# A change to a kernel

A Trainium2 kernel in raw Bass. Each change is traced through the code before it is run; then its result is given, and at the end why.

## The inputs

From the reference program:

~~~python
D_MODEL = 1024
BATCH = 1
SEQ = 256
DEPTH = 2
N_MIXERS = 2
PLE_DIM = 256
FFN_HIDDEN = ((8 * D_MODEL // 3 + 255) // 256) * 256
DA_HEADS = 8
DA_HEAD_DIM = D_MODEL // (2 * DA_HEADS)
Q_BLOCK = 128
NA_HEADS = 16
NA_HEAD_DIM = D_MODEL // NA_HEADS
GRID_W = 64
NA_KR = 8
NA_KC = 16
NORM_EPS = 1e-6
SUBLN_EPS = 1e-5
N_EVEN = (DEPTH + 1) // 2
N_ODD = DEPTH // 2
HEAD_DIM = 64
CONV_W = 3
A_W = D_MODEL // 2
B_W = D_MODEL - A_W
POOL_WINDOWS = (2, 4, 8, 16)
N_POOL = len(POOL_WINDOWS)
POOL_G = B_W // N_POOL
EV_IN_W = 3 * A_W + B_W
MIX_W = A_W + B_W
H_FOX = D_MODEL // (2 * HEAD_DIM)
H_MOBA = D_MODEL // (2 * HEAD_DIM)
H_ATT = H_FOX + H_MOBA
ATT_W = H_ATT * HEAD_DIM
OD_IN_W = 3 * ATT_W + H_FOX
ATTN_SCALE = HEAD_DIM ** -0.5
FOX_Q_BLOCK = 128
MOBA_BLOCK = 256
MOBA_TOPK = 3
MOBA_Q_CHUNK = 32
T5_BUCKETS = 32
T5_MAX_DIST = 128
FORGET_BIAS_INIT = 2.0
D_FF = 2816
RMS_EPS = 1e-6
_drawn_inputs = setup_inputs
def setup_inputs(seed=0):
    out = dict(first_inputs(seed))
    for name, value in second_inputs(seed + 1).items():
        if name != "x":
            out[name + "_2"] = value
    return out
def setup_inputs(seed=0):
    import zlib
    import numpy as np
    out = dict(_drawn_inputs(seed))
    spreads = {}
    factors = {'norm_ple': 5.121,
     'da_lambda_k1': 8.0,
     'da_lambda_q2': 8.0,
     'na_b_qkv': 3.552,
     'ffn_conv_b_2': 7.629}
    for name, (base, spread) in spreads.items():
        noise = np.random.default_rng([zlib.crc32(name.encode()), seed]).standard_normal(out[name].shape)
        drawn = base * np.exp(spread * noise) if base else spread * noise
        out[name] = jnp.asarray(drawn.astype(out[name].dtype))
    for name, factor in factors.items():
        out[name] = (out[name] * factor).astype(out[name].dtype)
    return out
~~~

## The kernel

This version passes the check below. Parts that the changes do not touch are left out, as marked.

~~~python
from contextlib import ExitStack
import numpy as np
import concourse.bass as bass
from concourse import mybir
F32 = mybir.dt.float32
F32R = mybir.dt.float32r
ALU = mybir.AluOpType
ACT = mybir.ActivationFunctionType
X = mybir.AxisListType.X
P = 128
D = 1024
S = 256
KT = D // P
TT = S // P
FFN = 2816
FT = FFN // P
HEADS = 16
PAIRS = HEADS // 2
DH = 64
# ... lines 20 to 25 left out
RING = 3
# ... lines 27 to 30 left out
COL_CONV = (32, 32 + 3 * FT)
COL_CONVB = (32 + 6 * FT, 32 + 7 * FT)
COL_SUBLN = 32 + 8 * FT
# ... lines 34 to 38 left out
def make_plan():
    plan = []
    for layer in (0, 1):
        plan += [(f"v{layer}", "T", 4), (f"qk{layer}", "F", 8), (f"wo{layer}", "G", 4),
                 (f"ffn{layer}", "F", FT), (f"down{layer}", "D", 12),
                 (f"proj{layer}", "G", 1), (f"gate{layer}", "F", 4)]
    plan += [("ev", "F", 8), ("evout", "G", 4), ("ffn2", "F", FT), ("down2", "D", 12),
             ("v3", "T", 4), ("f3", "F", 1), ("qk3", "F", 8), ("wo3", "G", 4),
             ("ffn3", "F", FT), ("down3", "T", FT // 2)]
# ... lines 48 to 58 left out
def width(c):
    for name, kind, n in PLAN:
        if START[name] <= c < START[name] + n:
            if name == "f3":
                return KT * F_W
            return 256 * D_TILES[(c - START[name]) % 3] if kind == "D" else CHUNK
# ... lines 65 to 77 left out
UNITS = 2 * PAIRS
SC_BASE = (0, UNITS, 2 * UNITS)
TR_BASE = (0, PAIRS, PAIRS + UNITS)
PV_BASE = (0, PAIRS, 2 * PAIRS)
STEPS = 2 * (8 + 4)
# ... lines 83 to 93 left out
GATE_BANKS = (7, 0, 1, 7)
EV_BANKS = (2, 3, 5, 0, 2, 3, 5, 2)
EV_FREE = (0, 0, 0, 0, 1, 2, 3, 5)
EVOUT_BANKS = (0, 1, 6, 7)
F3_BANK = 6
WIDE = ("ffn0", "ffn1", "ffn2", "ffn3", "down0", "down1", "down2", "down3")
FFN_BANKS = (((5, 6), (0, 1), (2, 3)), ((5, 6), (0, 1), (2, 3)), ((2, 3), (0, 1), (5, 6)),
             ((5, 6), (0, 1), (2, 3)))
DOWN_BANKS = ((0, 2, 5, 0), (0, 2, 5, 0), (0, 5, 2, 0))
def mixer_kernel(nc, w, cols, consts, evconst, out):
    with ExitStack() as ctx:
        def sb(name, shape, dt=F32, c=ctx):
            return c.enter_context(nc.sbuf_tensor(name, shape, dt))
        def sem(name):
            return ctx.enter_context(nc.semaphore(name))
        raw = sb("raw", [P, RING, CHUNK])
        whi = sb("whi", [P, RING, CHUNK], F32R)
        wlo = sb("wlo", [P, RING, CHUNK], F32R)
        h = sb("h", [P, KT, S])
        with ExitStack() as c:
            xs = [sb(f"x{i}", [P, KT, 2, S], F32R, c) for i in range(2)]
        with ExitStack() as c:
            spare = [sb(f"spare{i}", [P, KT, 2, S], F32, c) for i in range(2)]
        ctx.enter_context(nc.sbuf_tensor("x_region", [P, 2 * KT * 2 * S], F32))
        with ExitStack() as c:
            nab = sb("nab", [P, HEADS, TT * NEAR], F32, c)
            nmask = sb("nmask", [P, TT * NEAR], F32, c)
        with ExitStack() as c:
            t5b = sb("t5b", [P, 8, 384], F32, c)
            fkey = sb("fkey", [P, 8, S], F32, c)
        with ExitStack() as c:
            dist = sb("dist", [P, TT * S], F32, c)
            onrm = sb("onrm", [P, TT, P], F32, c)
            osq = sb("osq", [P, TT, P], F32, c)
        ctx.enter_context(nc.sbuf_tensor("bias_region", [P, HEADS * 6 * GRID_W], F32))
        with ExitStack() as c:
            hid = sb("hid", [P, FT, 2, S], F32R, c)
            gu = sb("gu", [P, RING, 2, S], F32, c)
            acc = sb("acc", [P, RING, S], F32, c)
        with ExitStack() as c:
# ... lines 134 to 140 stand in the diff
        vbias = prob[:, 2:4, :].rearrange("p a b -> p (a b)")
        with ExitStack() as c:
            z = sb("z", [P, 12, S], F32, c)
            pool = sb("pool", [P, 3, 4, 16 + S], F32, c)
            cval = sb("cval", [P, 4, S], F32, c)
# ... lines 146 to 152 stand in the diff
        rst = sb("rst", [P, S])
        ones = sb("ones", [P, P])
        col = sb("col", [P, NCOLS])
        gcol = sb("gcol", [P, 88])
        gmid = sb("gmid", [P, KT])
        gsc = sb("gsc", [P, KT])
        cst = sb("cst", [P, NCONST])
        lamv = sb("lamv", [P, 4, DH])
        tiny = sb("tiny", [P, 16])
        nmax = sb("nmax", [P, UNITS, TT])
        sums = sb("sums", [P, UNITS, TT])
        rsum = sb("rsum", [P, UNITS, TT])
        ostat = sb("ostat", [P, 3, PAIRS, TT])
        half = sb("half", [P, 16])
        fquery = sb("fquery", [P, TT, 8])
        fsum = sb("fsum", [P, 8])
        ps = ctx.enter_context(nc.psum_tensor("ps", [P, 8, 512], F32))
        x0_in = [sem(f"x0_in{p}") for p in range(4)]
        w0_in = [sem(f"w0_in{a}") for a in range(4)]
        w1_in = [sem(f"w1_in{a}") for a in range(2)]
        first_x = sem("first_x")
        piece_hi = sem("piece_hi")
        xg_ok = sem("xg_ok")
        first_hi = sem("first_hi")
        first_lo = sem("first_lo")
        w_in = [sem(f"w_in{i}") for i in range(RING)]
        w_hi = sem("w_hi")
        w_lo = sem("w_lo")
        w_used = sem("w_used")
        part_out = sem("part_out")
        gcol_in = sem("gcol_in")
        gmid_ok = sem("gmid_ok")
        dist_in = sem("dist_in")
        const_in = sem("const_in")
        lam_in = sem("lam_in")
        vbias_in = sem("vbias_in")
        p_in = sem("p_in")
        p_hi = sem("p_hi")
        p_lo = sem("p_lo")
        nab_in = sem("nab_in")
# ... lines 193 to 233 left out
        probT_ok = sem("probT_ok")
        pv_out = sem("pv_out")
# ... lines 236 to 271 left out
        def bank(b):
            return ps[:, b, :]
# ... lines 274 to 291 left out
        def scaled_pair(p):
            return probT[:, p % 2, :].rearrange("p (k t) -> p k t", k=2)
        def p_parts(layer):
            b = other(f"ple{layer}")
            return spare[1 - XBUF[f"ple{layer}"]][:, 2, :, :], b[:, 0:2, 0, :], b[:, 0:2, 1, :]
        def chunk_sources(name, i):
            W = w[name]
            if name == "f3":
                r = W.rearrange("(k p) n -> p k n", p=P)
                return [r[:, 0:4, :], r[:, 4:8, :]]
            if KIND[name] == "D":
                g, part = i // 3, i % 3
                row, n = 8 * P * part, D_TILES[part]
                r = W[row:row + P * n, 256 * g:256 * (g + 1)].rearrange("(k p) n -> p k n", p=P)
                return [r[:, 0:n // 2, :], r[:, n // 2:n, :]]
            if KIND[name] == "F":
                if name[:2] == "qk":
                    col0 = P * qk_tile(name, i)
                else:
                    col0 = 256 * (EV_ORDER[i] if name == "ev" else i)
                r = W[:, col0:col0 + 256].rearrange("(k p) n -> p k n", p=P)
                return [r[:, 0:4, :], r[:, 4:8, :]]
            row = 256 * (EVOUT_ORDER[i] if name in ("evout", "wo3") else i)
            r = W[row:row + 256, :].rearrange("(k p) n -> p k n", p=P)
            return [r[:, 0:1, :], r[:, 1:2, :]]
        def x_source(p):
            return w["x"][2 * p * P:(2 * p + 2) * P, :].rearrange("(k p) t -> p k t", p=P)
        def first_piece(t, q):
            if q < 4:
                return t[:, 0, 512 * q:512 * (q + 1)]
            return t[:, 1, D * (q - 4):D * (q - 3)]
        def chunk_slots(name, i):
            c = START[name] + i
            if KIND[name] in "TG":
                return [slot2(raw, c)[:, a:a + 1, :] for a in range(2)]
            s8 = slot8(raw, c, F_W if name == "f3" else 256)
            n = D_TILES[i % 3] if KIND[name] == "D" else KT
            return [s8[:, 0:n // 2, :], s8[:, n // 2:n, :]]
        EV_ORDER = (6, 7, 2, 3, 4, 5, 0, 1)
        EVOUT_ORDER = (2, 3, 0, 1)
        def qk_tile(name, i):
# ... lines 333 to 338 stand in the diff
            return (turn, jj - n) if jj >= n else (turn - 1, jj - n + RING)
        def ffn_chunks(engine, body):
            for jj in range(RING):
                body(0, jj)
            with engine.Fori(1, FT // RING) as turn:
                for jj in range(RING):
                    body(turn, jj)
            body(FT // RING, 0)
        gfin = spare[0][:, 0:2, :, :].rearrange("p a b t -> p (a b t)")
        def fsq(q):
            return spare[0][:, 4 + q, :, :].rearrange("p b t -> p (b t)")
        def hg_part(q):
            return spare[1][:, q, :, :].rearrange("p b t -> p (b t)")
        def y_part(q):
            return spare[1][:, 4 + q, :, :].rearrange("p b t -> p (b t)")
        def final_rstd(t):
            return fsum[:, 6 + t:7 + t]
        def gu_gate(i):
            return gu[:, i % RING, :, :].rearrange("p a b -> p (a b)")
        block = ctx.enter_context(nc.Block())
        @block.sync
        def _(sp):
            def load_x(p):
                sp.dma_start(h[:, 2 * p:2 * p + 2, :], x_source(p)).then_inc(x0_in[p], 16)
            def load_chunk(name, i):
                src, dst = chunk_sources(name, i), chunk_slots(name, i)
                c = START[name] + i
                for a in range(2):
                    sp.dma_start(dst[a], src[a]).then_inc(w_in[c % RING], 16)
            src, dst = chunk_sources("v0", 0), chunk_slots("v0", 0)
            for a in range(4):
                cs = slice((a % 2) * 512, (a % 2 + 1) * 512)
                sp.dma_start(dst[a // 2][:, :, cs], src[a // 2][:, :, cs]).then_inc(w0_in[a], 16)
            load_x(1)
            src, dst = chunk_sources("v0", 1), chunk_slots("v0", 1)
            for a in range(2):
                sp.dma_start(dst[a], src[a]).then_inc(w1_in[a], 16)
            load_x(2)
            load_x(3)
            load_chunk("v0", 2)
# ... lines 379 to 413 left out
        def _(gp):
# ... lines 415 to 423 left out
            nc.gpsimd.tensor_scalar(gsc[:], fin, D ** -0.5, None, ALU.mult).then_inc(gmid_ok, 1)
# ... lines 425 to 444 left out
            for layer in range(2):
                if layer == 0:
                    for j in range(PAIRS):
# ... lines 448 to 506 left out
        def _(ac):
# ... lines 508 to 512 left out
            def split(c, turn=0):
# ... lines 514 to 519 left out
                nc.scalar.copy(whi[:, c % RING, 0:n], raw[:, c % RING, 0:n]).then_inc(w_hi, 1)
            def split_first(q):
                ac.wait_ge(w0_in[q] if q < 4 else w1_in[q - 4], 16)
                nc.scalar.copy(first_piece(whi, q), first_piece(raw, q)
                               ).then_inc(w_hi if q in (3, 5) else first_hi, 1)
            def split_third():
                ac.wait_ge(w_in[2], 32)
                for kk in range(2):
                    nc.scalar.copy(slot2(whi, 2)[:, kk, :], slot2(raw, 2)[:, kk, :]
# ... lines 529 to 532 left out
            def split_p(layer):
                praw, phi, _ = p_parts(layer)
                ac.wait_ge(p_in, 16 * (layer + 1))
                nc.scalar.copy(phi, praw).then_inc(p_hi, 1)
# ... lines 537 to 542 left out
            def take_x(name, p):
                h_ready(name, p)
                if name == "mix1":
# ... lines 546 to 549 left out
                    nc.scalar.copy(xs[XBUF[name]][:, 2 * p:2 * p + 2, 0, :],
# ... lines 551 to 555 left out
            def squares(name, p):
# ... lines 557 to 564 left out
                nc.scalar.activation(square_tile(p), hpair(p), ACT.Square, scale=D ** -0.5
# ... lines 566 to 573 left out
                ins.then_inc(xg_ok, 1)
            def scaled_hi(a, p0):
                for p in range(p0, p0 + 2):
                    ac.wait_ge(xn_ok, 4 * a + p + 1)
                    nc.scalar.copy(xs[N_BUF][:, 2 * p:2 * p + 2, 0, :], scaled_pair(p)
                                   ).then_inc(xn_hi, 1)
            def copy_out(name, i):
                c, at = START[name] + i, qk_tile(name, i)
                ac.wait_ge(w_used, c + 1)
                scale = 0.125 if i % 2 == 0 else 1.0
                if name == "qk0":
                    dst = qkT[:, at:at + 2, :].rearrange("p f t -> p (f t)")
                    nc.scalar.activation(dst, bank(QK_BANKS[i % RING]), ACT.Copy, scale=scale
                                         ).then_inc(copied, 1)
                    return
                b0 = 2 * (i % 2)
                if name == "qk3":
                    nc.scalar.activation(qkT[:, at:at + 2, :], ps[:, b0:b0 + 2, S:2 * S], ACT.Copy,
                                         scale=scale).then_inc(qk_half, 1)
                    return
                if i == 0:
                    ac.wait_ge(cst_ok, 1)
                for f in range(2):
                    ins = nc.scalar.activation(qkT[:, at + f, :], bank(b0 + f)[:, S:2 * S],
                                               ACT.Identity, bias=pcol(COL_BQK + at + f),
                                               scale=scale)
                ins.then_inc(qk_half, 1)
            def attention(a):
                base, units = SC_BASE[a], UNITS
                qk, wo, _ = ATTENTIONS[a]
                ob = xs[O_BUF]
                def exps(u):
                    ac.wait_ge(max_ok, base + u + 1)
                    for t in range(TT):
                        off, n = span(a, t)
                        ins = nc.scalar.activation(prob[:, u % 4, off:off + n],
                                                   prob[:, u % 4, off:off + n], ACT.Exp,
                                                   bias=nmax[:, u, t:t + 1],
                                                   accum_out=sums[:, u, t:t + 1])
                    ins.then_inc(exp_ok, 1)
# ... lines 614 to 623 stand in the diff
                        ins = nc.scalar.activation(osq[:, t, :], bank(7)[:, t * P:(t + 1) * P],
                                                   ACT.Square, accum_out=ostat[:, 0, j, t:t + 1])
                    ins.then_inc(o_sq, 1)
                def take_o(j):
                    if a == 0:
                        if j == 0:
                            ac.wait_ge(cst_ok, 1)
                        ac.wait_ge(o_tr, j + 1)
                        nc.scalar.activation(ob[:, j, 0, :], bank(7)[:, S:2 * S], ACT.Copy,
                                             scale=pcol(COL_SUBLN)).then_inc(mix_hi, 1)
                    else:
                        ac.wait_ge(pv_out, PV_BASE[a] + j + 1)
                        nc.scalar.copy(ob[:, pair_at(a, j), 0, :], bank(7)[:, 0:S]
                                       ).then_inc(mix_hi, 1)
                for s in range(STEPS):
                    j = (s - 4) // 2
                    if s % 2 == 0:
                        if a == 0 and s >= 8:
                            take_o(j - 2)
                        if a and 0 <= j - 1 < PAIRS:
                            take_T(2 * j - 1)
                        if 0 <= j < PAIRS:
                            exps(2 * j)
                        if a == 0 and 0 <= j - 1 < PAIRS:
# ... lines 648 to 656 stand in the diff
                            take_T(2 * j)
                        if s < 16:
                            copy_out(qk, s // 2)
                        if s < STEPS - 3:
                            split(START[qk] + s // 2 + RING)
                    if s == (STEPS - 2 if a else STEPS - 3):
                        split(last(wo) - 1 + RING)
            def ffn(layer):
                name = f"ffn{layer}"
                conv = layer >= 2
                c0, base = START[name], FT * layer
                def value(jj):
                    return acc[:, jj:jj + 1, :] if conv else gu[:, jj:jj + 1, 0, :]
                def hi(turn, jj):
                    j = RING * turn + jj
                    ac.wait_ge(mul_ok, base + 1 + j)
                    nc.scalar.copy(hid[:, bass.ds(j, 1), 0, :], value(jj)).then_inc(hid_hi, 1)
                def silu(turn, jj):
                    j = RING * turn + jj
                    if conv:
                        ac.wait_ge(conv_ok, FT * (layer - 2) + 1 + j)
                        at = acc[:, jj, :]
                    else:
                        ac.wait_ge(gu_ok, base + 1 + j)
                        at = gu[:, jj, 0, :]
                    nc.scalar.activation(at, at, ACT.Silu).then_inc(silu_ok, 1)
                def chunk(turn, jj):
                    j = RING * turn + jj
                    one, two, three = (earlier(turn, jj, n) for n in (1, 2, 3))
                    b0 = FFN_BANKS[layer][jj][0]
                    if conv:
                        ac.wait_ge(w_used, c0 + 1 + j)
                        if three:
                            ac.wait_ge(mul_ok, base + 1 + three[1] + RING * three[0])
                        nc.scalar.copy(gu[:, jj, :, :], ps[:, b0:b0 + 2, S:2 * S]
                                       ).then_inc(part_ok, 1)
                        split(c0 + jj + RING, turn)
                        ac.wait_ge(gu_ok, base + 1 + j)
                        if three:
# ... lines 696 to 708 left out
                    nc.scalar.copy(gu[:, jj, :, :], ps[:, b0:b0 + 2, S:2 * S]
# ... lines 710 to 715 left out
                if conv:
                    silu(FT // RING, 0)
                    hi(FT // RING - 1, RING - 1)
                hi(FT // RING, 0)
# ... lines 720 to 724 left out
            def final():
                for q in range(4):
# ... lines 727 to 730 left out
                    nc.scalar.activation(fsq(q), bank(q), ACT.Square, scale=D ** -0.5,
# ... lines 732 to 740 left out
            nc.scalar.copy(sums[:, 0, :], ones[:, 0:TT])
# ... lines 742 to 812 left out
            nc.scalar.copy(eb[:, 0:4, 0, :], ya[:]).then_inc(mix_hi, 1)
# ... lines 814 to 841 left out
        def _(ve):
# ... lines 843 to 855 left out
            def half_split(c, part):
                ve.wait_ge(w_hi, c + 1)
                n = width(c) // 2
                cs = slice(part * n, (part + 1) * n)
# ... lines 860 to 863 left out
            def split_first(q):
                if q < 2:
                    ve.wait_ge(piece_hi, q + 1)
                elif q in (3, 5):
# ... lines 868 to 890 left out
            def lo_x(name, p):
                n, x = NORM[name], xs[XBUF[name]]
                if name == "mix1":
                    pair = slice(2 * p, 2 * p + 2)
# ... lines 895 to 1025 left out
            def lambdas():
                ve.wait_ge(lam_in, 16)
                for i in range(2):
                    ins = nc.vector.tensor_tensor_reduce(
                        out=onrm[:, 0, i * DH:(i + 1) * DH], in0=lamv[:, 2 * i, :],
# ... lines 1031 to 1062 left out
            def attention(a):
# ... lines 1064 to 1068 left out
                def bias_max(u):
# ... lines 1070 to 1073 left out
                    elif u >= 4:
# ... lines 1075 to 1082 left out
                    elif a == 1:
# ... lines 1084 to 1103 left out
                    if a < 2:
                        rows = near(pr) if a else pr.rearrange("p (t k) -> p t k", t=TT)
                        ins = nc.vector.tensor_reduce(nmax[:, u, :], rows, X, ALU.max, negate=True)
# ... lines 1107 to 1143 left out
                    ve.wait_ge(o_rstd, j + 1)
                    if j:
                        ve.wait_ge(o_tr, j)
                    for t in range(TT):
                        ins = nc.vector.tensor_scalar(onrm[:, t, :], bank(7)[:, t * P:(t + 1) * P],
                                                      ostat[:, 2, j, t:t + 1], None, ALU.mult)
                    ins.then_inc(o_norm, 1)
                def lo_out(j):
                    ve.wait_ge(mix_hi, MIX_BASE[wo] + j + 1)
                    if a == 0:
                        ins = nc.vector.scalar_tensor_tensor(
                            out=ob[:, j, 1, :], in0=bank(7)[:, S:2 * S], scalar=pcol(COL_SUBLN),
                            in1=ob[:, j, 0, :].bitcast(F32), op0=ALU.mult, op1=ALU.subtract)
                    else:
                        at = pair_at(a, j)
                        ins = nc.vector.tensor_tensor(ob[:, at, 1, :], bank(7)[:, 0:S],
                                                      ob[:, at, 0, :].bitcast(F32), ALU.subtract)
                    ins.then_inc(mix_lo, 1)
                if a == 1:
                    ve.wait_ge(v_ok, 4 * a + 4)
                    nc.vector.memset(prob[:, :, NEAR:S], 0.0)
                if a == 0:
                    ve.wait_ge(lam_exp, 1)
                    link(nc.vector.tensor_tensor(tiny[:, 5:6], tiny[:, 3:4], tiny[:, 2:3],
                                                 ALU.subtract))
                    link(nc.vector.tensor_scalar(tiny[:, 4:5], tiny[:, 5:6], -LAM_INIT, None,
                                                 ALU.add))
                def add_halves(i):
                    ve.wait_ge(qk_half, 8 * (a - 1) + i + 1)
                    at, b0 = qk_tile(qk, i), 2 * (i % 2)
                    dst = qkT[:, at:at + 2, :]
                    nc.vector.scalar_tensor_tensor(
                        out=dst, in0=ps[:, b0:b0 + 2, 0:S], scalar=0.125 if i % 2 == 0 else 1.0,
                        in1=dst, op0=ALU.mult, op1=ALU.add).then_inc(copied, 1)
                for s in range(STEPS):
                    j = (s - 4) // 2
                    if s % 2 == 0:
                        if 0 <= j < PAIRS:
                            bias_max(2 * j)
# ... lines 1183 to 1194 stand in the diff
                        add_halves(s // 2)
                        if s > 1:
                            half_split(START[qk] + s // 2 - 1 + RING, 1)
                    elif 3 <= s < STEPS - 1:
                        split(START[qk] + s // 2 - 1 + RING)
                    if a == 0 and 0 <= j < PAIRS:
                        normalise(2 * j)
                        normalise(2 * j + 1)
                    if a == 0 and 0 <= j - 1 < PAIRS:
                        norm_o(j - 1)
            def ffn(layer):
                name = f"ffn{layer}"
                conv = layer >= 2
                c0, base = START[name], FT * layer
                def value(jj):
                    return acc[:, jj:jj + 1, :] if conv else gu[:, jj:jj + 1, 0, :]
                def lo(turn, jj):
                    j = RING * turn + jj
                    ve.wait_ge(hid_hi, base + 1 + j)
                    nc.vector.tensor_tensor(hid[:, bass.ds(j, 1), 1, :], value(jj),
                                            hid[:, bass.ds(j, 1), 0, :].bitcast(F32), ALU.subtract
                                            ).then_inc(hid_lo, 1)
                def mul(turn, jj):
                    j = RING * turn + jj
                    ve.wait_ge(silu_ok, base + 1 + j)
                    at = acc[:, jj, :] if conv else gu[:, jj, 0, :]
                    nc.vector.tensor_tensor(at, at, gu[:, jj, 1, :], ALU.mult).then_inc(mul_ok, 1)
                def taps(turn, jj):
                    j = RING * turn + jj
                    def tap(i):
                        return col[:, bass.ds(COL_CONV[layer - 2] + i + 3 * j, 1)]
                    a, n = acc[:, jj, :], FT * (layer - 2) + 1 + j
                    ve.wait_ge(conv_a, n)
                    nc.vector.scalar_tensor_tensor(
                        out=a[:, 1:S], in0=gu[:, jj, 0, 0:S - 1], scalar=tap(1),
                        in1=a[:, 1:S], op0=ALU.mult, op1=ALU.add).then_inc(conv_b, 1)
                    ve.wait_ge(conv_b, n)
                    nc.vector.scalar_tensor_tensor(
                        out=a[:, 2:S], in0=gu[:, jj, 0, 0:S - 2], scalar=tap(0),
                        in1=a[:, 2:S], op0=ALU.mult, op1=ALU.add).then_inc(conv_ok, 1)
                def chunk(turn, jj):
# ... lines 1236 to 1239 left out
                    n = FT * layer + 1 + j
# ... lines 1241 to 1267 left out
                if conv:
                    taps(FT // RING, 0)
                mul(FT // RING, 0)
                lo(FT // RING - 1, RING - 1)
                lo(FT // RING, 0)
# ... lines 1273 to 1474 left out
        def _(pe):
# ... lines 1476 to 1511 left out
            def f_both(b, c, x, ready):
                hi, lo = slot8(whi, c), slot8(wlo, c)
                pe.wait_ge(w_lo, c + 1)
                for k in range(KT):
                    ready(k)
                    for f in range(2):
                        cs = slice(f * P, (f + 1) * P)
# ... lines 1519 to 1521 left out
            def f_tile(b, c, f, x, between=None, turn=0):
                hi, lo = slot8(whi, c), slot8(wlo, c)
                pe.wait_ge(w_lo, c + 1 + RING * turn)
                dst, cs = bank(b)[:, f * S:(f + 1) * S], slice(f * P, (f + 1) * P)
# ... lines 1526 to 1532 left out
            def f_chunk(b, c, name, fresh=False, turn=0, middle=None):
# ... lines 1534 to 1542 left out
                for k in range(KT):
                    x_ready(name, k)
                    for f in range(2):
                        cs = slice(f * P, (f + 1) * P)
# ... lines 1547 to 1549 left out
            def f_pair(banks, c, name):
                x = xs[XBUF[name]]
                for k0, k1 in ((0, 4), (4, 6), (6, KT)):
                    for i in range(2):
                        hi, lo = slot8(whi, c + i), slot8(wlo, c + i)
                        pe.wait_ge(w_lo, c + i + 1)
                        for k in range(k0, k1):
                            x_ready(name, k)
                            for f in range(2):
                                cs = slice(f * P, (f + 1) * P)
# ... lines 1560 to 1580 left out
            def wide_tile(b, c, f, x, between):
                hi, lo = slot8(whi, c), slot8(wlo, c)
                pe.wait_ge(w_lo, c + 1)
                dst, cs = bank(b), slice(f * P, (f + 1) * P)
# ... lines 1585 to 1598 left out
            def wide_chunk(banks, c, x, nk, fresh=None, turn=0, start=True, stop=True,
# ... lines 1600 to 1602 left out
                cols = [slice(f * P, (f + 1) * P) for f in range(2)]
# ... lines 1604 to 1632 left out
            def g_tile(banks, c, kk, d, x, start, stop):
                hi, lo = slot2(whi, c), slot2(wlo, c)
                ds = slice(d * P, (d + 1) * P)
# ... lines 1636 to 1648 left out
            def g_last(name, banks, x, ds, between=None):
                c = last(name)
                pe.wait_ge(w_lo, c + 1)
                for d in ds:
# ... lines 1653 to 1658 left out
                    elif d % 2 == 1:
                        ins.then_inc(part_out, 1)
            def g_row(name, banks, kk, x, between):
                c = last(name)
                pe.wait_ge(w_lo, c + 1)
                for d in range(KT):
# ... lines 1665 to 1669 left out
                    elif kk == 1 and d % 2 == 1:
                        ins.then_inc(part_out, 1)
            def first_chunk(x, hi, lo, v_banks):
                def product(part, weights, kk, n, start):
                    cs = slice(n * 512, (n + 1) * 512)
# ... lines 1675 to 1678 left out
                for kk in range(2):
                    pe.wait_ge(x_hi, kk + 1)
                    for n in range(2):
                        if kk == 0:
                            pe.wait_ge(piece_hi, n + 1)
                        elif n == 0:
# ... lines 1685 to 1700 left out
            def t_op(name, xname):
# ... lines 1702 to 1705 left out
                for i in range(4):
# ... lines 1707 to 1710 left out
                    def piece(kk, t, n):
                        k = 2 * i + kk
                        ts, cs = slice(t * P, (t + 1) * P), slice(n * 512, (n + 1) * 512)
# ... lines 1714 to 1748 left out
            def ffn(layer):
                name = f"ffn{layer}"
                c0 = START[name]
                def chunk(turn, jj):
                    first = isinstance(turn, int) and turn == 0
                    fresh = first and jj == 0
                    if not first:
                        pe.wait_ge(sum_ok, FT * layer + 1 + jj + RING * (turn - 1))
                    elif jj:
# ... lines 1758 to 1766 left out
            def down(layer, name):
                base = FT * layer
                for i in range(12):
# ... lines 1770 to 1772 left out
                    if part == 0 and g < 3:
                        pe.wait_ge(sum_ok, base + FT - 2 + g)
# ... lines 1775 to 1781 left out
            def down_t():
                n_chunks = COUNT["down3"]
                for i in range(n_chunks):
# ... lines 1785 to 1787 left out
                    pe.wait_ge(hid_lo, 3 * FT + 2 * i + 2)
                    def piece(kk, t, n):
                        f = 2 * i + kk
                        ts, cs = slice(t * P, (t + 1) * P), slice(n * 512, (n + 1) * 512)
                        dst, end = bank(2 * t + n), f == FT - 1
# ... lines 1793 to 1807 left out
            def attention(a):
# ... lines 1809 to 1811 left out
                def scores(j):
                    if j % 2 == 0:
                        pe.wait_ge(copied, COPY_BASE[qk] + j + 2)
                    if j:
                        pe.wait_ge(sc_free, base + 2 * j)
                    at = pair_at(a, j)
                    for t in range(TT):
                        off, n = span(a, t)
                        ts = slice(t * P, (t + 1) * P)
                        for m in range(2):
                            rows = slice(DH * m, DH * (m + 1))
                            k0 = NEAR_AT * t if a == 1 else 0
                            ins = mm(bank(4 + m)[:, off:off + n], qkT[rows, at, ts],
                                     qkT[rows, 8 + at, k0:k0 + n], start=True, stop=True)
                            if t == 1:
                                ins.then_inc(sc_out, 1)
                def transposes(u):
                    k = TR_BASE[a] + u
                    pe.wait_ge(prob_ok, k + 1)
                    if k >= 1:
                        pe.wait_ge(probT_ok, k)
                    src = prob[:, (2 * u if a == 0 else u) % 4, :]
                    for kt in range(TT):
                        for t in range(TT):
                            off, n = span(a, t)
                            if a == 1:
                                off = NEAR * t
                            elif kt * P >= n:
                                continue
                            ins = nc.tensor.transpose(bank(6)[:, tcol(a, kt, t):
                                                              tcol(a, kt, t) + P],
                                                      src[:, off + kt * P:off + (kt + 1) * P],
                                                      ident)
                    ins.then_inc(prob_tr, 1)
                def times_v(j):
                    b = bank(7)
                    if a == 0:
                        pe.wait_ge(probT_ok, j + 1)
                        if j:
                            pe.wait_ge(mix_lo, j)
                        pt = probT[:, j % 2, :]
                        for t in range(TT):
                            for kt in range(TT):
                                ins = mm(b[:, t * P:(t + 1) * P],
                                         pt[:, tcol(a, kt, t):tcol(a, kt, t) + P],
                                         v[:, kt, j * P:(j + 1) * P], start=(kt == 0),
                                         stop=(kt == TT - 1))
                    else:
                        pe.wait_ge(probT_ok, TR_BASE[a] + 2 * j + 2)
                        if j:
                            pe.wait_ge(mix_lo, MIX_BASE[wo] + j)
                        for kt in range(TT):
                            if a == 1:
                                q0, at = NEAR_AT * kt, S * kt
                                q1 = q0 + NEAR
                            else:
                                q0, q1 = P * kt, S
# ... lines 1869 to 1875 stand in the diff
                                         skip_group_check=a == 1)
                    ins.then_inc(pv_out, 1)
                def o_transposes(j):
                    pe.wait_ge(o_norm, j + 1)
                    for t in range(TT):
                        ins = nc.tensor.transpose(bank(7)[:, S + t * P:S + (t + 1) * P],
                                                  onrm[:, t, :], ident)
# ... lines 1883 to 1902 stand in the diff
                    j = (s - 4) // 2
                    between = lambda: halfway(s)
                    if s == 2 and a:
                        pe.wait_ge(v_ok, 4 * a + 2)
                    if s == 4:
                        pe.wait_ge(v_ok, 4 * (a + 1))
                        if a == 0:
                            pe.wait_ge(const_in, 32)
                    if a == 0 and s % 2 == 0 and 0 <= j < PAIRS and j % 2:
                        scores(j)
                    if s < 16:
                        i = s // 2
                        if a:
                            if s % 2 == 0 and i >= 2:
                                pe.wait_ge(copied, COPY_BASE[qk] + i - 1)
                            if a == 1 and s == 0:
                                wide_both((0, 1), START[qk], x,
                                          lambda k: pe.wait_ge(xn_lo, 4 * a + k // 2 + 1))
                            elif a == 2 or s > 1:
                                wide_tile(2 * (i % 2) + s % 2, START[qk] + i, s % 2, x, between)
                            continue
                        if s % 2 == 0 and i >= RING:
                            pe.wait_ge(copied, COPY_BASE[qk] + i - RING + 1)
                        if s == 0:
                            f_both(QK_BANKS[0], START[qk], x,
                                   lambda k: pe.wait_ge(xn_lo, 4 * a + k // 2 + 1))
                        elif s > 1:
                            f_tile(QK_BANKS[i % 3], START[qk] + i, s % 2, x, between)
                    else:
                        i, kk = (s - 16) // 2, s % 2
                        if s == 16:
                            pe.wait_ge(copied, COPY_BASE[qk] + 7)
                        pe.wait_ge(mix_lo, MIX_BASE[wo] + min(2 * i + kk + 1 + (a > 0 and i == 3), 8))
                        at = pair_at(a, 2 * i)
                        if i == 3 and a == 0:
                            g_row(wo, WO_BANKS[wo], kk, ob[:, at + kk, :, :], between)
                        elif i < 3:
                            g_piece(wo, WO_BANKS[wo], i, kk, ob[:, at + kk, :, :], between,
                                    last_copy if s == 16 else None)
                        else:
                            g_last(wo, WO_BANKS[wo], [ob[:, at, :, :], ob[:, at + 1, :, :]],
                                   range(4 * kk, 4 * kk + 4), between)
                    if s % 2 == 0 and 0 <= j - 1 < PAIRS:
# ... lines 1946 to 2011 left out
            pe.wait_ge(sum_ok, 4 * FT - 1)
# ... lines 2013 to 2034 left out
    return (np.broadcast_to(a, (P, TT, NEAR)) for a in places)
def constants():
# ... lines 2037 to 2049 left out
    inv = np.broadcast_to(inv[None], (P, 4, S)).copy()
# ... lines 2051 to 2061 left out
def kernel(**inputs):
# ... lines 2063 to 2077 left out
    w_f = np.zeros((D, F_W), np.float32)
# ... lines 2079 to 2106 left out
    out = nc.dram_tensor("out", (S, D), F32, kind="ExternalOutput").ap()
# ... lines 2108 to 2122 left out
    return r.results[0]["out"].reshape(1, S, D)
~~~

## The check

Each version is built for the chip and then run in the instruction-level simulator with its race detector on. The run must end, and the outputs must be finite and agree with the reference within bounds. A version can fail by a data race, a semaphore race, a deadlock, NaN or inf, wrong values, a read of memory that it has not written, or a refusal by the build. The simulator fills memory that was never written with NaN and refuses most reads of bytes that still belong to an earlier tile. The race detector takes semaphore waits and drains, with what follows from them, as order. Queue order serves between TensorE's matmuls and transposes, except in the row-tile case below; on another engine it does not order a compute instruction's write after an earlier compute instruction's read, whatever the distance. It also counts as data races, when nothing orders them, two engines on one PSUM bank and 32-partition quadrant, reads included; two matmuls from different row tiles of one tiling mode into one bank and quadrant; and two Pool instructions in which different Q7 cores both read or both write the same 16 partitions, the cores being counted from each operand's start partition. A wait on an engine's compute instruction covers its earlier compute instructions. Most reads of SBUF or PSUM bytes last written under another tensor's name are refused, padding included.

## Change 1, to the kernel above

~~~diff
--- before.py
+++ after.py
@@ -134,7 +134,7 @@
             qkT = sb("qkT", [P, 16, S], F32, c)
             v = sb("v", [P, TT, D], F32, c)
             prob = sb("prob", [P, 4, TT * S], F32, c)
-            probT = sb("probT", [P, 2, TT * S], F32, c)
+            probT = sb("probT", [P, 4, TT * S], F32, c)
             fbias = sb("fbias", [P, 8, 384], F32, c)
             frow = sb("frow", [8, S], F32, c)
         xg = qkT[:, 8:16, :]
@@ -146,7 +146,7 @@
             ya = sb("ya", [P, 4, S], F32, c)
             pw = sb("pw", [P, 4, P], F32, c)
             icnt = sb("icnt", [P, 4, S], F32, c)
-        region = max(2 * FT * S + 3 * RING * S, 16 * S + TT * D + 6 * TT * S + 8 * 384 + S)
+        region = max(2 * FT * S + 3 * RING * S, 16 * S + TT * D + 8 * TT * S + 8 * 384 + S)
         ctx.enter_context(nc.sbuf_tensor("mix_region", [P, region], F32))
         sq = sb("sq", [P, 2, 2 * S])
         ssum = sb("ssum", [P, 2, 2 * S])
@@ -333,6 +333,12 @@
             return 8 * (i % 2) + (2 * (i // 2) + (4 if name == "qk3" else 0)) % PAIRS
         def pair_at(a, j):
             return (j + 4) % PAIRS if a == 2 else j
+        def pair_out(a, s):
+            if a == 2:
+                return (s - 7) // 2 if s % 2 and 7 <= s < STEPS - 1 else None
+            if s >= STEPS - 4:
+                return s - (STEPS - 4) + PAIRS - 2 if s < STEPS - 2 else None
+            return (s - 9) // 2 if s % 2 and s >= 9 else None
         def earlier(turn, jj, n):
             if isinstance(turn, int) and RING * turn + jj < n:
                 return None
@@ -614,10 +620,13 @@
                 def take_T(u):
                     k = TR_BASE[a] + u
                     ac.wait_ge(prob_tr, k + 1)
-                    if k >= 2:
+                    if a == 1:
+                        ac.wait_ge(pv_out, PV_BASE[a] + max(u // 2 - 1, 0))
+                    elif k >= 2:
                         ac.wait_ge(pv_out, k - 1 if a == 0 else PV_BASE[a] + u // 2)
                     n = (512, S + NEAR, 384)[a]
-                    nc.scalar.copy(probT[:, k % 2, 0:n], bank(6)[:, 0:n]).then_inc(probT_ok, 1)
+                    nc.scalar.copy(probT[:, k % (4 if a == 1 else 2), 0:n], bank(6)[:, 0:n]
+                                   ).then_inc(probT_ok, 1)
                 def square_o(j):
                     ac.wait_ge(pv_out, j + 1)
                     for t in range(TT):
@@ -648,9 +657,11 @@
                             take_T(j - 1)
                         if 0 <= j < PAIRS:
                             exps(2 * j + 1)
+                        if a and pair_out(a, s) is not None:
+                            take_o(pair_out(a, s))
                     else:
-                        if a and 0 <= j - 1 < PAIRS:
-                            take_o(j - 1)
+                        if a and pair_out(a, s) is not None:
+                            take_o(pair_out(a, s))
                         if a == 0 and 0 <= j - 1 < PAIRS:
                             square_o(j - 1)
                         if a and 0 <= j < PAIRS:
@@ -1183,12 +1194,14 @@
                             bias_max(2 * j + 1)
                         if a == 0 and s >= 8:
                             lo_out(j - 2)
+                        if a and pair_out(a, s) is not None:
+                            lo_out(pair_out(a, s))
                         continue
                     if a and 0 <= j < PAIRS:
                         normalise(2 * j)
                         normalise(2 * j + 1)
-                    if a and 0 <= j - 1 < PAIRS:
-                        lo_out(j - 1)
+                    if a and pair_out(a, s) is not None:
+                        lo_out(pair_out(a, s))
                     if a and s < 16:
                         if s > 1:
                             half_split(START[qk] + s // 2 - 1 + RING, 0)
@@ -1869,7 +1882,7 @@
                                 at = tcol(a, kt, kt)
                             for m in range(2):
                                 u = 2 * pair_at(a, j) + m
-                                rows, pt = slice(DH * m, DH * (m + 1)), probT[:, m, :]
+                                rows, pt = slice(DH * m, DH * (m + 1)), probT[:, ((2 * j if a == 1 else 0) + m) % 4, :]
                                 ins = mm(b[rows, q0:q1], v[:, kt, u * DH:(u + 1) * DH],
                                          pt[:, at:at + q1 - q0],
                                          start=(kt == 0), stop=(kt == TT - 1),
@@ -1883,20 +1896,34 @@
                     ins.then_inc(o_tr, 1)
                 def halfway(s):
                     j = (s - 4) // 2
-                    if s % 2 == 0 and 0 <= j < PAIRS and (a or j % 2 == 0):
-                        scores(j)
-                    if a == 0:
-                        if s % 2 == 0 and s >= 8:
-                            o_transposes(j - 2)
+                    if a == 1:
+                        if s % 2 == 0 and 0 <= j - 2 < PAIRS - 1:
+                            times_v(j - 2)
+                        if s % 2 == 0 and 0 <= j < PAIRS:
+                            scores(j)
+                        if s % 2 == 0 and 0 <= j - 1 < PAIRS:
+                            transposes(2 * j - 1)
+                        if s % 2 == 1 and j == PAIRS:
+                            times_v(PAIRS - 1)
+                        if s % 2 == 1 and 0 <= j < PAIRS:
+                            transposes(2 * j)
+                        return
+                    if a == 2:
+                        if s % 2 == 0 and 0 <= j < PAIRS:
+                            scores(j)
                         if s % 2 == 1 and 0 <= j - 1 < PAIRS:
                             times_v(j - 1)
-                    elif s % 2 == 1 and 0 <= j <= PAIRS:
-                        if j:
-                            times_v(j - 1)
-                        if j < PAIRS:
+                        if s % 2 == 1 and 0 <= j < PAIRS:
                             transposes(2 * j)
-                    elif s % 2 == 0 and 0 <= j - 1 < PAIRS:
-                        transposes(2 * j - 1)
+                        if s % 2 == 0 and 0 <= j - 1 < PAIRS:
+                            transposes(2 * j - 1)
+                        return
+                    if s % 2 == 0 and 0 <= j < PAIRS and j % 2 == 0:
+                        scores(j)
+                    if s % 2 == 0 and s >= 8:
+                        o_transposes(j - 2)
+                    if s % 2 == 1 and 0 <= j - 1 < PAIRS:
+                        times_v(j - 1)
                 def last_copy():
                     pe.wait_ge(copied, COPY_BASE[qk] + 8)
                 for s in range(STEPS):
~~~

### Trace

1. The hunks, in order.
- `probT` goes from two to four slots of `TT * S`, which moves `fbias` and `frow`.
- `region` takes `8 * TT * S` in place of `6 * TT * S`.
- New helper `pair_out(a, s)` names the pair whose output leaves at step s.
- `take_T` for a == 1: new `pv_out` wait, slot `k % 4`.
- ACT: `take_o` follows `pair_out`, at even steps too.
- DVE: `lo_out` follows `pair_out`, at even steps too.
- `times_v` for a == 1 reads `probT` slot `(2 * j + m) % 4`.
- `halfway` is split by attention; for a == 1, `times_v` comes later (bank 7, `mix_lo`, `probT_ok`, `pv_out`).

2. Space. In floats per partition: qkT 16*256 = 4096, v 2048, prob 2048, probT 4*512 = 2048, fbias 3072, frow 256. The sum is 13568. The new second term is 4096 + 2048 + 4096 + 3072 + 256 = 13568. The first term is 2*22*256 + 3*3*256 = 11264 + 2304 = 13568. The maximum was 13568 before (against 12544) and stays there, so the reserved region covers the views exactly and no later tensor moves.

3. Do the moved views meet a new neighbour? qkT, v, prob and probT slots 0 and 1 (8192 to 9216) keep their places, so `scaled_pair` and `vbias` are untouched. Slots 2 and 3 take 9216 to 10240, inside `hid` tiles 18 and 19. ACT first writes them at take_T(2), after a `prob_tr` wait. That increment is PE's and follows every read by down0; a wait covers PE's earlier instructions. fbias now lies at 10240 to 13312 and frow at 13312 to 13568, over the end of hid, gu and acc. The acc bytes are used by ffn2, whose hidden results feed down2 before the v3 and f3 work. The lines that write fbias and frow are left out; by the layer order in `PLAN` they belong between ffn2 and ffn3. The ev views pw (8384 to 8896) and icnt (8896 to 9920) belong after ffn1. No printed conflict.

4. Slot numbers. TR_BASE = (0, 8, 24), so for a == 1 `k % 4` = u % 4. Units 0, 1 use slots 0, 1; units 2, 3 use 2, 3; unit 4 uses 0; units 14, 15 use 2, 3. `times_v(j)` reads 2j and 2j+1 modulo 4: pair 0 reads 0, 1, pair 1 reads 2, 3, pair 7 reads 2, 3. These match. For a == 2 k = 24 + u gives u % 2, and the read index is m. These match too.

5. Can take_T overwrite a slot before its reader is done? The wait is `PV_BASE[a] + max(u // 2 - 1, 0)` with PV_BASE[1] = 8. u = 0: 8, all of attention 0. u = 4: 9, pair 0 done, the old reader of slot 0. u = 5: 9. u = 15: 8 + 6 = 14, pairs 0 to 5 done, pair 5 being the last reader of slots 2, 3. For a == 2, u = 0 waits 16, all of attention 1. The value is exact, so this closes.

6. `pair_out` for a == 1: s = 9, 11, ..., 19 gives 0 to 5; s = 20 gives 6; s = 21 gives 7; s = 22, 23 None. Each pair comes once and in order. For a == 2: s = 7 to 21 odd gives 0 to 7, the same as the old `j - 1`. For a == 0 every use is guarded by `a and`.

7. PE order for a == 1. s = 5: transposes(0). s = 6: scores(1), transposes(1). s = 7: transposes(2). s = 8 (j = 2): times_v(0), scores(2), transposes(3). s = 18 (j = 7): times_v(5), scores(7), transposes(13). s = 20 (j = 8): times_v(6), transposes(15). s = 21: times_v(7). All eight pairs are covered; at s = 22, j - 2 = 7 is not below 7. For a == 2 the calls and their order are the old ones; for a == 0 likewise.

8. Is there a cycle at a middle trip, s = 12 (j = 4)? PE times_v(2) needs `probT_ok` 8+6, from take_T(5) at ACT step 10, and `mix_lo` 2, from lo_out(1) at DVE step 11. That needs take_o(1) at ACT step 11, which needs pair 1, issued at PE step 10. ACT step 11 opens with take_o(1), then take_T(6), which needs transposes(6) at PE step 11 and pv 8+2, pair 1 at PE step 10. transposes(6) needs normalise(6) at DVE step 11, before lo_out(1) there, and exps(6) at ACT step 10. copy_out at step 11 waits for the chunk PE ends at step 11, whose between holds only transposes(6). ACT step 12 opens with take_T(7), needing transposes(7) at PE step 12; that follows times_v(2) and scores(4). scores(4) needs sc_free for units up to 7, which DVE handled at step 10. Every need points to earlier work.

9. The tail. PE s = 20 waits mix_lo 5 and then, in times_v(6), 6, given by lo_out(5) at DVE step 19. ACT step 20 does take_T(15), which needs transposes(15), issued after times_v(6); then take_o(6) needs pair 6, issued earlier in that same PE step. DVE step 20 reaches `lo_out(pair_out(a, s))` before `continue`. PE s = 21 waits 6, then times_v(7) needs mix_lo 7 (DVE step 20) and probT_ok 8+16 (take_T(15)). take_o(7) and lo_out(7) follow at step 21. PE s = 22 waits min(6+0+1+1, 8) = 8, given by lo_out(7), which depends on nothing from s = 22. No hang. g_piece's body is left out, but steps 20 and 21 already had work in its `between`.

10. Banks. Bank 7: times_v(j) waits mix_lo j, so both readers of pair j-1 are done; lo_out waits mix_hi, so ACT and DVE do not read the bank together. For j = 0 the attention 0 readers finished before its last wo row, at s = 23, which waits for `mix_lo` 8, and VectorE's later reads of bank 7, for gate0 and v1, finished before PE passes its wait for `v_ok` 8 at s = 4 of attention 1. Bank 6: transposes waits `probT_ok` k. The Trainium skill's PSUM page says two engines on one bank and quadrant collide even when both read; these waits exclude that. The flag `start=(kt == 0)` keeps its place, and no other matmul enters bank 7 between kt 0 and kt 1.

11. prob reuse. The transposes keep their steps, so whatever wait stands under `elif u >= 4` (left out) meets either an unchanged `prob_tr` or, were it `pv_out` for pair j-2, a times_v placed before scores(j). Neither makes a cycle.

12. Are all reads written? take_T writes `0:n` of the slot and times_v reads S*kt to S*kt + NEAR, within S + NEAR. Slots 2 and 3 are written under `probT` before pair 1 reads them. Operand types and shapes are as before.

13. Weighing: no fault follows from the printed lines. The riskiest access is take_T(4)'s write to slot 0, closed by `ac.wait_ge(pv_out, PV_BASE[a] + max(u // 2 - 1, 0))` at 9. The remaining doubt is the moved fbias and frow, whose writers are not printed. The forecast is a pass.

Verdict before the run: it passes the check (chance of passing: 90 in 100).

### Result

The version passed the check.

## Why change 1 passed

A near version deadlocked:

~~~text
DeadlockException: Deadlock detected!
simulate(): machine quiescent with 65 timeline(s) still parked — deadlock:
  core 0 I-10404: parked on SemWait { wait: SyncWait { sync_type: semaphore, id: 140, ant_name: Some("x_lo"), wait_mode: sem_ge_imm, wait_value: Some(73), wait_reg: None }, receive_overhead_ns: 29 }
  core 0 I-10425: p
~~~

From that version to this one:

~~~diff
--- before.py
+++ after.py
@@ -336,5 +336,5 @@
         def pair_out(a, s):
             if a == 2:
-                return (s - 7) // 2 if s % 2 and s >= 7 else None
+                return (s - 7) // 2 if s % 2 and 7 <= s < STEPS - 1 else None
             if s >= STEPS - 4:
                 return s - (STEPS - 4) + PAIRS - 2 if s < STEPS - 2 else None
~~~

The easiest place to break is the last odd step of attention 2. The loop `for s in range(STEPS)` runs s = 0 to 23. In `pair_out`, a == 2 gives `(s - 7) // 2`, so s = 7 to 21 yields pairs 0 to 7. The bound `7 <= s < STEPS - 1` makes s = 23 yield None, as the removed guard `0 <= j - 1 < PAIRS` did.

The near version tests only `s >= 7`, so s = 23 yields pair 8. There `take_o(8)` waits for `pv_out` at `PV_BASE[a] + j + 1` = 16 + 8 + 1 = 25. The printed calls of `times_v` number 3 × 8 = 24, and `halfway` issues no ninth pair. ScalarE stays parked, and `lo_out(8)` on VectorE waits for the `mix_hi` increment behind it. The message names `x_lo` at 73 for I-10404, not `pv_out`. That wait is likely downstream, on work queued behind the stuck engines. The rule comes from the code: a wait needs an increment that reaches its value.

For a == 1, s = 22 and 23 give None through `s < STEPS - 2`, and the four-slot reuse is held by the wait on `PV_BASE[a] + max(u // 2 - 1, 0)`.

On a chip. No chip run of this version is shown, and a pass in the simulator leaves that open.

The trace in hindsight. The forecast was right. Step 6 decided it: attention 2 yields pairs 0 to 7 at s = 7 to 21, "the same as the old `j - 1`", though it leaves s = 23 of attention 2 unstated. Steps 5, 8 and 9 close slot reuse and the tail; their counts 9, 14, 24 and 8 recount correctly. 

Step 3 on the writers of `fbias` and `frow`, step 10 on bank 7 (`WO_BANKS` is not printed) and step 11 on the wait under `elif u >= 4` rested partly on left-out lines. The pass settles these for the simulator's check only. Step 13 called the slot 0 write riskiest; the near run broke at the helper's range instead.

To carry over. When a range guard moves into a helper that returns a pair index, evaluate the helper at every step up to the last for each attention, and compare the highest wait value with the number of increments issued.
